# A change to a kernel

A Trainium2 kernel in raw Bass. Each change is traced through the code before it is run; then its result is given, and at the end why.

## The inputs

From the reference program:

~~~python
D_MODEL = 1024
BATCH = 1
SEQ = 256
DEPTH = 2
N_MEM = 256
XA_HEADS = 4
XA_HD = D_MODEL // XA_HEADS
W_A = D_MODEL
H_A = 8
HD_A = W_A // H_A
CONV_A = 4
C_RG = 8.0
W_B = D_MODEL // 2
POOL_WINDOWS = (2, 4, 8, 16)
G_B = len(POOL_WINDOWS)
HD_B = W_B // G_B
IN_AB = 2 * W_A + W_B
OUT_AB = W_A + W_B
CONV_C = 31
D_FF = 3 * D_MODEL
CONV_F = 3
EPS = 1e-6
N_EVEN = (DEPTH + 1) // 2
N_ODD = DEPTH // 2
DEPTH_2 = 1
HEAD_DIM = 64
BLOCK = 128
DIL_PATTERNS = ((128, 1), (512, 4), (2048, 16))
N_DIL_GROUPS = 3
DIL_HEADS_PER_GROUP = 8
DIL_HEADS = N_DIL_GROUPS * DIL_HEADS_PER_GROUP
DIL_WIDTH = DIL_HEADS * HEAD_DIM
DIL_MERGED = DIL_HEADS_PER_GROUP * HEAD_DIM
SWA_WINDOW = 128
SWA_Q_HEADS = 16
SWA_KV_HEADS = 2
SWA_Q_WIDTH = SWA_Q_HEADS * HEAD_DIM
SWA_KV_WIDTH = SWA_KV_HEADS * HEAD_DIM
IN_WIDTHS = (DIL_WIDTH, DIL_WIDTH, DIL_WIDTH, SWA_Q_WIDTH, SWA_KV_WIDTH, SWA_KV_WIDTH, D_MODEL, D_MODEL)
IN_WIDTH = sum(IN_WIDTHS)
MOE_GROUPS = 4
EXPERTS_PER_GROUP = 8
def setup_inputs(seed=0):
    out = dict(first_inputs(seed))
    for name, value in second_inputs(seed + 1).items():
        if name != "x":
            out[name + "_2"] = value
    return out
def setup_inputs(seed=0):
    import zlib
    import numpy as np
    out = dict(_drawn_inputs(seed))
    spreads = {}
    factors = {'a_gate_x_b': 8.0,
     'a_gate_a_b': 8.0,
     'c_norm': 8.501,
     'c_b_pw1': 14.597,
     'c_ln_b': 7.907,
     'c_b_pw2': 2.7,
     'xa_norm': 8.0,
     'xa_mem_norm': 6.512,
     'f_dw_b': 8.106,
     'b_group_2': 8.0,
     'b_router_2': 2.939,
     'c_dw_b': 8.0,
     'c_ln_g': 3.129}
    for name, (base, spread) in spreads.items():
        noise = np.random.default_rng([zlib.crc32(name.encode()), seed]).standard_normal(out[name].shape)
        drawn = base * np.exp(spread * noise) if base else spread * noise
        out[name] = __import__('jax').numpy.asarray(drawn.astype(out[name].dtype))
    for name, factor in factors.items():
        out[name] = (out[name] * factor).astype(out[name].dtype)
    return out
~~~

## The kernel

This version passes the check below. Parts that the changes do not touch are left out, as marked.

~~~python
from contextlib import ExitStack, contextmanager
import numpy as np
import concourse.bass as bass
from concourse import mybir
F32 = mybir.dt.float32
F32R = mybir.dt.float32r
ACT = mybir.ActivationFunctionType
ALU = mybir.AluOpType
AX = mybir.AxisListType
P = 128
T = 256
TT = T // P
D = 1024
KC = D // P
SLAB = 1024
EPS = 1e-6
NEG = -1e30
FF = 3 * D
FJ = FF // P
NE = 32
DE = 512
CAP = 64
# ... lines 23 to 33 left out
SPLIT = 4
# ... lines 35 to 53 left out
C0, _n = {}, 0
for _name, _k in COLS:
    C0[_name] = _n
    _n += _k
NCOL = _n
# ... lines 59 to 153 left out
class At:
    def __init__(self, base, step=0, i=None):
        self.base, self.step, self.i = base, step, i
    def __add__(self, k):
        return At(self.base + k, self.step, self.i)
    def of(self, f):
        a = f(self.base)
        if self.i is None:
            return a
        return self.i * (f(self.base + self.step) - a) + a
class Program:
    def __init__(self, eng, chain):
        self.eng, self.chain, self.count, self.last, self.before = eng, chain, {}, None, []
    def done(self, ins, sem=None):
        sem = self.chain if sem is None else sem
        if self.last is not None:
            self.before = self.before[-1:] + [(self.last, self.count[self.last.name])]
        ins.then_inc(sem, 1)
        base, k = self.count.get(sem.name, (None, 0))
        self.count[sem.name] = (base, k + 1)
        self.last = sem
    def fence(self, back=0):
        if self.last is not None:
            sem, (base, k) = self.before[-back] if back else (self.last, self.count[self.last.name])
            self.eng.wait_ge(sem, k if base is None else base + k)
# ... lines 179 to 181 left out
        before = {s.name: self.count.get(s.name, (None, 0))[1] for s in raised}
# ... lines 183 to 191 left out
        self.last = last
def program(nc, stream, cols_in, konst_in, masks_in, x_in, mem_in, router_in, out):
    ctx = ExitStack()
    with ctx:
        first_free = (nc.sbuf_base + 63) // 64 * 64
        def sb(name, where, at_kb, shape, dt=F32):
            return nc.alloc_sbuf_tensor_at(name, shape, dt, offset=first_free + OFF[where] + int(at_kb * KB))
        sems = {}
        def S(name):
            if name not in sems:
                sems[name] = ctx.enter_context(nc.semaphore(name))
            return sems[name]
# ... lines 204 to 216 left out
        cols = sb("cols", "cols", 0, [P, NCOL])
# ... lines 218 to 243 left out
        hf = sb("hf", "arena", 8, [P, KC, T])
        htok_hi = sb("h_by_token_hi", "arena", 0, [P, TT, D], F32R)
        htok_lo = sb("h_by_token_lo", "arena", 16, [P, TT, D], F32R)
        onehot = sb("onehot", "arena", 24, [P, 2, TT, 4 * CAP], F32R)
        silu = sb("silu", "arena", 28, [P, DE])
        hide = sb("hidden_e", "arena", 30, [P, DE])
        ht = sb("hidden_turned", "arena", 32, [P, DE // P, 2 * CAP])
# ... lines 251 to 253 left out
        zeros = sb("zeros", "arena", 44, [P, T], F32R)
        xg = sb("gathered", "ah", 0, [P, 2, KC, 4, CAP])
# ... lines 256 to 263 left out
        idle = max(HALF, S0["moe"] - SHORT1)
# ... lines 265 to 267 left out
        rk = sb("router_konst", "konst", 0.5, [P, KC * 36 + P + CAP])
        rw = rk[:, 0:KC * 36].rearrange("p (k n) -> p k n", k=KC)
        until = rk[:, KC * 36:KC * 36 + P]
        slot_no = rk[:, KC * 36 + P:KC * 36 + P + CAP]
        place = sb("place", "konst", 2.5, [P, TT, NE])
        gates = sb("gates", "konst", 2.75, [P, TT, NE])
        chosen = sb("chosen", "konst", 3, [P, TT, NE])
        slot_gate = sb("slot_gate", "konst", 3.25, [P, 2])
# ... lines 276 to 282 stand in the diff
        parts = sb("mean_parts", "tmp", 4.5, [P, T])
        rstd_b = sb("rstd_b", "tmp", 5.5, [P, T])
        sm = sb("small", "tmp", 6.5, [P, 128])
        ms, rcol, mhalf = sm[:, 0:2], sm[:, 2:4], sm[:, 4:6]
        ms_first, ms_final, r_final = sm[:, 80:82], sm[:, 82:84], sm[:, 84:86]
# ... lines 288 to 295 left out
        pw = [ctx.enter_context(nc.psum_tensor(f"pw{n}", [P, 512], F32)) for n in range(4)]
        acc = [ctx.enter_context(nc.psum_tensor(f"acc{n}", [P, 512], F32)) for n in range(4)]
        def acc_of(n):
            return acc[n // 2][:, (n % 2) * T:(n % 2) * T + T]
        def wout_of(n):
            return pw[n // 2][:, (n % 2) * T:(n % 2) * T + T]
        def col(name, n=0, step=0, i=None):
            if i is None:
                return cols[:, C0[name] + n:C0[name] + n + 1]
            return cols[:, bass.ds(i * step + (C0[name] + n), 1)]
# ... lines 306 to 329 left out
        def wait_expert(eng, s):
            m = s + -S0["moe"]
# ... lines 332 to 337 left out
            n |= 1
            if n < KC - 1:
                eng.wait_ge(acc_full, (KC - 1) * ACCS[phase] + n + 1)
            else:
                wait_slab(eng, At(S0[phase] + dict(PHASES)[phase] - 1))
# ... lines 343 to 349 stand in the diff
            return acc[1 + c % 3]
        def expert_at(n):
            return n % 2, n // 2
        def gu_slab(p):
            return S0["moe"] + (24 * p - 8 if p else 0)
# ... lines 355 to 362 left out
        def per_trip(p, i):
            return At(p, 4 if i is not None else 0, i)
        def score_bank(m, g, e):
            if m > 4:
                return pw[e]
            return acc[2 * ((g if m < 4 else 1) % 2) + e]
# ... lines 369 to 380 left out
        def _(sp):
# ... lines 382 to 398 left out
            def shift_out(lo, hi, dst, landed):
                n = T + CONV_C - TURNS + 1
                sp.wait_ge(S("glu_out"), hi)
                for turn in range(TURNS):
                    for b in range(P // 32):
                        sp.dma_start(dst[32 * turn:32 * turn + 32, :, b, :],
                                     hpad[32 * b:32 * b + 32, lo:hi, turn:turn + n]).then_inc(landed, 16)
# ... lines 406 to 431 left out
            def load_expert(m, d):
                n = m.base % RING
                if m.base >= RING:
                    wait_slab(sp, m + (S0["moe"] - RING))
# ... lines 436 to 439 left out
                elif RAW - idle + 4 <= n < RAW + 4:
                    wait_split(sp, At(max(s for s in range(S0["moe"]) if slot_of(s) == n - (RAW - idle) - 4)))
                elif n == RAW + 4:
                    wait_slab(sp, At(S0["moe"] - 1))
# ... lines 444 to 457 left out
            sp.wait_ge(S("overflow_known"), 1)
# ... lines 459 to 471 left out
        def _(act):
# ... lines 473 to 492 left out
            act.dma_start(cols[:], cols_in).then_inc(S("cols_in"), 16)
# ... lines 494 to 601 left out
            def glu(name, J):
                base = S0[name]
                def step(j, i=None):
                    def slab(kind):
                        return At(glu_slab(base, J, kind, j), 12 if i is not None else 0, i)
                    jj = At(j, 4 if i is not None else 0, i)
                    if j != 1:
                        split(slab("g") + AHEAD)
                    split(slab("u") + AHEAD)
                    if j == 0:
                        split(slab("u") + (1 + AHEAD))
                    act.wait_ge(S("ffn_conv"), (jj + 1).of(lambda n: n + ffn0(name)))
                    A.done(act.activation(cf[:, j % 2, :], cf[:, j % 2, :], ACT.Gelu_apprx_tanh), S("ffn_act"))
                    if 2 <= j < J - 1:
                        split(At(slab("u").base + 1 + AHEAD, 12 if i is not None else 0, i))
                    act.wait_ge(S("ffn_hidden"), (jj + 1).of(lambda n: n + ffn0(name)))
                    A.done(act.activation(yh[:, j % 4, :], hid[:, j % 2, :], ACT.Copy), S("ffn_hid_hi"))
                    if j == J - 1:
                        split(slab("u") + (1 + AHEAD))
# ... lines 621 to 675 left out
            squares(x, lambda c: wait_new_x(act, "f1", c), "both")
# ... lines 677 to 732 left out
            act.dma_start(rk[:], router_in).then_inc(S("router_in"), 16)
# ... lines 734 to 736 left out
            row_splits("wout")
            squares(x, lambda c: wait_new_x(act, "wout", c))
            act.wait_ge(rstd_ready, NORMS["moe"] + 1)
            for j in range(4):
                act.wait_ge(S("h_turned"), j + 1)
                A.done(act.activation(htok_hi[:, j // 2, 512 * (j % 2):512 * (j % 2) + 512], pw[j][:, :], ACT.Copy,
# ... lines 743 to 760 stand in the diff
                    wait_slab(act, At(gu_slab(p + 1) + 23, 96 if i is not None else 0, i) if p + 1 < PAIRS_E
                              else At(NSLAB - 1))
                A.done(act.activation(ye_hi[:, 512 * h:512 * h + 512], pw[2 + h][:, :], ACT.Copy), S("expert_out_hi"))
            def turned_out(p):
                act.wait_ge(S("hidden_turned"), (p + 1).of(lambda n: n))
# ... lines 766 to 770 left out
            def period(p, i):
# ... lines 772 to 777 left out
                if p < 14:
                    gather_out(At(4 + 2 * p, 8 if i is not None else 0, i))
                    gather_out(At(5 + 2 * p, 8 if i is not None else 0, i))
                back_out(pp)
                wait_slab(act, At(gu_slab(p) + 15, 96 if i is not None else 0, i))
# ... lines 783 to 787 left out
            moe_schedule(A, {S("expert_out_hi"): 8, S("hidden_turned_out"): 4, S("gathered_out"): 8,
# ... lines 789 to 795 left out
            act.wait_ge(S("overflow_known"), 1)
# ... lines 797 to 808 left out
            squares(x, lambda c: wait_new_x(act, "moe", c))
        @block.gpsimd
        def _(pool):
# ... lines 812 to 830 left out
            for n in range(20):
# ... lines 832 to 835 left out
                if n in (7, 10, 13, 16):
# ... lines 837 to 839 left out
                    for j in range(g + 1):
                        d, dst = 1 << j, t[2 + j % 2][:]
# ... lines 842 to 863 left out
            def glu(name, J):
                base = S0[name]
                def step(j, i=None):
                    st = 12 if i is not None else 0
                    g = At(glu_slab(base, J, "g", j), st, i)
                    jj = At(j, 4 if i is not None else 0, i)
                    if j != 1:
                        split(g + AHEAD)
                    split(g + (1 + AHEAD))
                    if j == 0:
                        rstd(name)
                    if j != 1 and j < J - 1:
                        split(g + (2 + AHEAD))
                    pool.wait_ge(S("ffn_hid_hi"), (jj + 1).of(lambda n: n + ffn0(name)))
                    G.done(pool.tensor_tensor(yl[:, j % 4, :], hid[:, j % 2, :], yh[:, j % 4, :].bitcast(F32),
                                              ALU.subtract), S("ffn_hid_lo"))
                    if j == J - 1:
                        split(g + (2 + AHEAD))
# ... lines 882 to 912 left out
        def _(dve):
# ... lines 914 to 950 left out
            def take_sums(phase, bias=None, sums=acc_of):
                for c in range(KC):
# ... lines 953 to 958 left out
                    if bias is None:
                        ins = dve.tensor_tensor(x[:, c, :], sums(c), x[:, c, :], ALU.add)
                    else:
                        ins = dve.scalar_tensor_tensor(x[:, c, :], acc_of(c), col(bias, c), x[:, c, :],
                                                       ALU.add, ALU.add)
                    V.done(ins, acc_out)
            def col_out(name, n, dst, scale=None, by=None, slab=None):
                u = USE0[name] + n
                wait_slab(dve, At(S0[name] + (n if slab is None else slab)))
                b = pw[u % 4][:, 0:T]
                if by is None:
                    ins = dve.tensor_copy(dst, b)
                elif scale is None:
                    ins = dve.tensor_tensor(dst, b, by, ALU.mult)
                else:
                    ins = dve.scalar_tensor_tensor(dst, b, scale, by, ALU.mult, ALU.mult)
                V.done(ins, empty_v)
            dve.memset(ones[:], 1.0).then_inc(S("ones"), 1)
# ... lines 977 to 1154 left out
            def glu(name, J):
                base, l = S0[name], name[-1]
                def step(j, i=None):
                    st, st4 = (12, 4) if i is not None else (0, 0)
                    g = At(glu_slab(base, J, "g", j), st, i)
                    jj = At(j, st4, i)
                    u = USE0[name] + 2 * j
                    if j == 1:
                        norm_take(name, rstd_b[:])
                        gate(0, At(0), At(base), None)
                        up(0, At(0), At(base + 1), USE0[name] + 1)
                    if j != 1 and j < J - 1:
                        split(g + AHEAD)
                    if j >= 1:
                        gate(j, jj, g, i)
                    if j == J - 1:
                        split(g + AHEAD)
                    split(g + (1 + AHEAD))
                    if j == 0:
                        norm_parts(name)
                        norm_mean(name)
                        norm_diag(name)
                    if j >= 1:
                        up(j, jj, g + 1, u + 1)
                    if j == J - 1:
                        dve.wait_ge(S("ffn_hid_lo"), j + 1 + ffn0(name))
                    if j != 1:
                        split(g + (2 + AHEAD))
# ... lines 1183 to 1380 left out
            for m in range(NH + 1):
# ... lines 1382 to 1399 left out
                elif m < NH:
# ... lines 1401 to 1404 left out
                    for qt in range(TT):
                        V.done(dve.tensor_tensor(esink4[:, 2 * qt:2 * qt + 2], nmax4[:, 2 * qt:2 * qt + 2],
                                                 sink_pair(cols[:, C0["sinks"]:C0["sinks"] + 16], m), ALU.add),
# ... lines 1408 to 1415 left out
                    V.done(dve.tensor_tensor(den4, den4, esink4, ALU.add))
                    V.fence()
                    V.done(dve.reciprocal(rec4, den4))
# ... lines 1419 to 1431 left out
            def mixed_low(c):
                dve.wait_ge(S("mixed_hi"), c + 1)
                V.done(dve.scalar_tensor_tensor(yl[:, c, :], gt[:, c, :], 0.5, yh[:, c, :].bitcast(F32),
                                                ALU.mult, ALU.subtract), S("mixed_lo"))
            for c in range(KC):
                branch_out("brs", 8, [c])
                V.fence()
                V.done(dve.tensor_tensor(gt[:, c, :], gt[:, c, :], gt[:, 8 + c, :], ALU.add), S("mixed"))
                if c:
# ... lines 1441 to 1513 stand in the diff
                for q in range(TT):
                    at = place[:, q, 4 * g.base:4 * g.base + 4] if g.i is None else \
                        place[:, q, bass.ds(g.i * (4 * g.step) + 4 * g.base, 4)]
                    V.done(dve.tensor_tensor(onehot[:, g.base % 2, q, :].rearrange("p (e s) -> p e s", e=4),
# ... lines 1518 to 1525 stand in the diff
                V.done(dve.tensor_tensor(ye_lo[:, w], pw[2 + h][:, :], ye_hi[:, w].bitcast(F32), ALU.subtract),
                       S("expert_out_lo"))
            def period(p, i):
                pp = per_trip(p, i)
                if p >= 2:
                    y_lo(pp + -2, 0)
                    y_lo(pp + -2, 1)
                if p % 2 == 0 and p < 14:
                    make_onehot(At(p // 2 + 1, 2 if i is not None else 0, i))
                dve.wait_ge(S("slots_turned_out"), (pp + 1).of(lambda n: n))
                for e in range(2):
                    sl = slice(CAP * e, CAP * e + CAP)
# ... lines 1538 to 1545 left out
            moe_schedule(V, {S("expert_out_lo"): 8, S("hidden_done"): 4, S("slot_gates"): 8, S("onehot"): 4},
# ... lines 1547 to 1552 left out
            over = dve.value_load(overflow[0:1, 0:1], min_val=0, max_val=1)
            with dve.If(over > 0):
                dve.wait_ge(S("scattered"), PAIRS_E - 1 + KC)
                for q in range(TT):
                    dve.tensor_scalar(gates[:, q, :], gates[:, q, :], rcol[:, q:q + 1], None, ALU.mult) \
                        .then_inc(S("dense_gates"), 1)
                for c in range(KC):
                    dve.tensor_scalar(dense_h[:, c, :], x[:, c, :], col("g_ffn", c), None, ALU.mult) \
# ... lines 1561 to 1568 left out
                dve.wait_ge(S("dense_down"), NE + 2)
# ... lines 1570 to 1579 left out
        def _(pe):
# ... lines 1581 to 1587 left out
            def sq_sums(name, bank=0, weights=None):
                for c in range(KC):
                    pe.wait_ge(sq_ready, KC * sq_no(name) + max(c, 2 * bank + 1) + 1)
                    rows = slice(32 * (c % 4), 32 * (c % 4) + 32)
                    last = pe.matmul(acc[bank][rows, 0:T], ones[:, 0:32] if weights is None else weights[:, c, :],
                                     sq[:, c, :], start=(c < 4), stop=(c >= 4),
                                     skip_group_check=True)
                last.then_inc(stat_full, 1)
            def norm_column(name, bank=0):
                pe.wait_ge(parts_ready, NORMS[name] + 1)
                for q in range(TT):
                    last = pe.matmul(acc[bank][:, q:q + 1], parts_of(name)[:, q * P:q * P + P], ones[:, 0:1], start=True, stop=True)
                last.then_inc(col_full, 1)
# ... lines 1601 to 1605 left out
            def drain(u):
                for who, sem in (("v", empty_v), ("a", empty_a)):
                    if u and emptied(u - 1, who):
                        pe.wait_ge(sem, emptied(u - 1, who))
            def col_slab(s, u, hi, lo, wait_n=None, first_ready=None):
                wait_split(pe, s)
                if wait_n is not None:
# ... lines 1613 to 1667 left out
            def row_slab(s, k, first, last, sums=acc_of, free=None):
                wait_split(pe, s)
                for n in range(KC):
                    if free:
                        free(n)
                    ins = tile3(sums(n), s, n, yh[:, k, :], yl[:, k, :], first and n % 2 == 0, last,
                                skip_group_check=True)
                    if last and n < KC - 1:
                        ins.then_inc(acc_full, 1)
                ins.then_inc(slab_done, 1)
# ... lines 1678 to 1685 left out
            def value_slab(s, kk, banks, hi, lo, between=None):
                wait_split(pe, s)
                slot = s.base % SPLIT
                for e in range(2):
                    k, w = 2 * kk + e, slice(e * 512, e * 512 + 512)
                    for q in range(TT):
                        dst, tk = banks[q][:, :], slice(q * P, q * P + P)
# ... lines 1693 to 1698 left out
            def values(s0, u0, hi, lo, half, hook=None, between=None):
                for q in range(TT):
                    wait_emptied(pe, u0 + 2 * half + q - 4)
                for kk in range(4):
                    value_slab(At(s0 + 4 * half + kk), kk, [pw[(u0 + 2 * half + q) % 4] for q in range(TT)], hi, lo,
                               between)
                    if hook:
                        hook(kk)
# ... lines 1707 to 1711 left out
            def conv():
                pe.wait_ge(acc_out, KC * ACCS["pw2"])
                pe.wait_ge(rstd_b_ready, NORMS["c"] + 1)
                for c in range(KC):
# ... lines 1716 to 1721 left out
                    for j in range(STEPS):
                        for b in range(P // 32):
                            w = (j * 4 + b) * 32
                            ins = pe.matmul(conv_acc(c)[32 * b:32 * b + 32, 0:T], raw[:, slot_of(s.base), w:w + 32],
                                            shifted(c)[:, b, TURNS * j:TURNS * j + T], start=(j == 0),
                                            stop=(j == STEPS - 1), skip_group_check=True)
                    ins.then_inc(slab_done, 1)
# ... lines 1729 to 1787 left out
            def glu(name, J):
# ... lines 1789 to 1798 left out
                def step(j, i=None):
                    st, st4 = (12, 4) if i is not None else (0, 0)
                    g, jj = At(glu_slab(base, J, "g", j), st, i), At(j, st4, i)
                    if j == 0:
                        lead(name, name, name)
                    if j >= 2:
                        bank_free(j, jj, "g")
                        col_slab(g, u0 + 2 * j, ah, al)
                        bank_free(j, jj, "u")
                    if j >= 1:
                        col_slab(g + 1, u0 + 2 * j + 1, ah, al, None, spread_at(name) if j == 1 else None)
                    if j >= 2:
                        if j == 2:
                            pe.wait_ge(acc_out, KC * ACCS[name])
                            pe.wait_ge(rstd_b_ready, NORMS[name] + 1)
                        row(j - 2, jj + -2, g + 2)
# ... lines 1815 to 1824 left out
            pe.wait_ge(S("ones"), 1)
# ... lines 1826 to 1918 left out
            for q in range(TT):
                wait_emptied(pe, u + q - 4)
                dst, slot, tk = pw[(u + q) % 4][:, 0:P], s.base % SPLIT, slice(q * P, q * P + P)
# ... lines 1922 to 1949 left out
            def scores(m, g):
# ... lines 1951 to 1957 left out
                for qt in range(TT):
                    for e in range(2):
                        qc, kc, half = heads_at(kind, heads_of(m)[e], g)
                        last = pe.matmul(score_bank(m, g, e)[:, keys_of(qt)], q2[half:half + 64, qc, qt * P:qt * P + P],
                                         k2[half:half + 64, kc, 0:P * (qt + 1)], start=True, stop=True,
                                         skip_group_check=True)
# ... lines 1964 to 2026 left out
                    if m != 7:
                        fill(m, 0)
                    mix2(m - 1, 0)
                    fill(m, 0 if m == 7 else 1)
            fill(NH, 2)
# ... lines 2032 to 2047 stand in the diff
                    last = pe.transpose(pw[j][:, n * P:n * P + P],
# ... lines 2049 to 2069 stand in the diff
                    for e in range(2):
                        rows = slice(CAP * e, CAP * e + CAP)
                        ins = pe.matmul(pw[bank + h][rows, :], stationary(e),
                                        ring[(s.base + e - S0["moe"]) % RING][:, 512 * h:512 * h + 512], start=first, stop=last,
                                        skip_group_check=True)
                        if h == 1:
                            ins.then_inc(slab_done, 1)
# ... lines 2077 to 2081 left out
            def turn_slots(p):
                w = slice(2 * CAP * (p.base % 2), 2 * CAP * (p.base % 2) + 2 * CAP)
                hot = [onehot[:, p.base // 2 % 2, q, w].bitcast(F32) for q in range(TT)]
                for q in range(TT):
                    pe.transpose(pw[3][:, q * P:q * P + P], hot[q], ident[:])
                for q in range(TT):
                    g = gates[:, q, 2 * p.base:2 * p.base + 2] if p.i is None else \
                        gates[:, q, bass.ds(p.i * (2 * p.step) + 2 * p.base, 2)]
                    last = pe.matmul(pw[3][:, T:T + 2], hot[q], g, start=(q == 0), stop=(q == 1))
                last.then_inc(S("slots_turned"), 1)
            def zero_sums(first):
                for c in range(KC):
                    last = pe.matmul(acc_of(c), zeros[:, 0:P], zeros[:], start=(first and c % 2 == 0),
                                     stop=not first, skip_group_check=True)
                return last
            def scatter(p, i):
# ... lines 2098 to 2102 left out
                for c in range(KC):
                    if ending and c % 4 == 0:
                        pe.wait_ge(S("expert_out_lo"), 2 * p + 1 + c // 4)
                    for part in (ye_hi, ye_lo):
                        last = pe.matmul(acc_of(c), part[:, c * P:c * P + P], back[:, p % 2, :],
                                         start=False, stop=(p == PAIRS_E - 1 and part is ye_lo),
                                         skip_group_check=True)
                    if ending and c < KC - 1:
                        last.then_inc(S("scattered"), 1)
                last.then_inc(S("scattered"), 1)
            def down(p, s0, i):
                for k in range(DE // P):
                    both(At(s0 + 2 * k, 96 if i is not None else 0, i),
                         lambda e: ht[:, k, CAP * e:CAP * e + CAP], 2, k == 0, k == DE // P - 1)
            def period(p, i):
# ... lines 2118 to 2126 stand in the diff
                        if p >= 2:
                            pe.wait_ge(S("expert_out_lo"), pp.of(lambda n: 2 * n - 2))
                        else:
                            pe.wait_ge(S("gathered_out"), 6)
                        turn(pp + -1)
                    if k == 2 and p == 1:
# ... lines 2133 to 2135 left out
                    if k == 3 and p < 14:
                        if p % 2 == 0:
                            pe.wait_ge(S("onehot"), pp.of(lambda n: n + 4))
                        if p:
                            pe.wait_ge(S("slot_gates"), pp.of(lambda n: 2 * n))
                        gather(At(4 + 2 * p, 8 if i is not None else 0, i))
                    if k == 4 and p < 14:
                        if p >= 1:
                            pe.wait_ge(S("hidden_turned_out"), pp.of(lambda n: n))
                        gather(At(5 + 2 * p, 8 if i is not None else 0, i))
# ... lines 2146 to 2151 stand in the diff
                    if p < 14:
                        pe.wait_ge(S("gathered_out"), pp.of(lambda n: 2 * n + 6))
# ... lines 2154 to 2164 stand in the diff
                for p in range(2, 6):
                    period(p, i)
            period(14, None)
            period(15, None)
            last_p = PAIRS_E - 1
            pe.wait_ge(S("expert_out_lo"), 2 * last_p)
# ... lines 2171 to 2175 left out
            over = pe.value_load(overflow[0:1, 0:1], min_val=0, max_val=1)
            with pe.If(over > 0):
# ... lines 2178 to 2180 left out
                with pe.Fori(0, NE) as i:
# ... lines 2182 to 2195 left out
                    for k in range(DE // P):
                        for c in range(KC):
                            last = pe.matmul(acc_of(c), raw[:, 8 + k, c * P:c * P + P], dense_turned[:, k, :],
                                             start=False, stop=False, skip_group_check=True)
# ... lines 2200 to 2237 left out
def _layout(i):
    a = {k: np.asarray(v) for k, v in i.items()}
    w_in = a["ab_w_in"][0]
    gates = np.zeros((4, P, SLAB), np.float32)
# ... lines 2242 to 2250 left out
    w2 = a["w_in_2"][0]
# ... lines 2252 to 2261 left out
    both = np.concatenate([a["w_e_gate_2"][0], a["w_e_up_2"][0]], 2).reshape(NE, KC, P, SLAB)
# ... lines 2263 to 2272 left out
    cols = {"ab_norm": _channels(a["ab_norm"][0]), "a_conv_w": _taps(a["a_conv_w"][0]),
# ... lines 2274 to 2293 left out
    konst = np.concatenate([np.eye(P), np.broadcast_to(inv, (P, 4 * T))], 1).astype(np.float32)
# ... lines 2295 to 2304 left out
    router = np.concatenate([a["w_group_2"][0], a["w_router_2"][0]], 1).reshape(KC, P, 36).transpose(1, 0, 2)
    router = np.concatenate([router.reshape(P, -1), np.triu(np.ones((P, P), np.float32)),
# ... lines 2307 to 2321 left out
~~~

## The check

Each version is built for the chip and then run in the instruction-level simulator with its race detector on. The run must end, and the outputs must be finite and agree with the reference within bounds. A version can fail by a data race, a semaphore race, a deadlock, NaN or inf, wrong values, a read of memory that it has not written, or a refusal by the build. The simulator fills memory that was never written with NaN and refuses most reads of bytes that still belong to an earlier tile.

## Change 1, to the kernel above

~~~diff
--- before.py
+++ after.py
@@ -276,7 +276,8 @@
         most = sb("most", "konst", 3.375, [P, 1])
         overflow = sb("overflow", "konst", 3.5, [P, 1], mybir.dt.int32)
         lg = sb("logits", "konst", 5, [P, TT, 36])
-        rt = sb("router_tmp", "konst", 5.5, [P, TT, 60])
+        rt = sb("router_tmp", "konst", 5.5, [P, TT, 8])
+        pick = sb("router_pick", "konst", 5.5625, [P, 224])
         ones = sb("ones", "tmp", 0, [P, P])
         t = [sb(f"t{n}", "tmp", 0.5 + n, [P, T]) for n in range(5)]
         diag = sb("diag", "tmp", 4.5, [P, TT, P])
@@ -343,7 +344,7 @@
         def wait_new_x(eng, phase, c):
             eng.wait_ge(acc_out, KC * ACCS[phase] + c + 1)
         def gather_bank(j):
-            return j if j < 4 else 3 - j % 2
+            return (acc[0], acc[3], acc[1], acc[2])[j] if j < 4 else pw[3 - j % 2]
         def shifted(c):
             return shifted0[:, c, :, :] if c < EARLY_C else shifted1[:, c - EARLY_C, :, :]
         def conv_acc(c):
@@ -743,18 +744,18 @@
                                       scale=rcol[:, j // 2:j // 2 + 1]), S("h_turned_hi"))
             def router_exps():
                 for q in range(TT):
-                    act.wait_ge(S("group_max"), q + 1)
+                    act.wait_ge(S("group_max"), 1)
                     A.done(act.activation(rt[:, q, 4:8], lg[:, q, 0:4], ACT.Exp, bias=rt[:, q, 0:1],
                                           accum_out=rt[:, q, 1:2]))
                 for q in range(TT):
-                    act.wait_ge(S("expert_gap"), q + 1)
+                    act.wait_ge(S("expert_gap"), 1)
                     A.done(act.activation(rt[:, q, 2:3], rt[:, q, 3:4], ACT.Exp), S("expert_exp"))
             router_exps()
             def gather_out(j):
                 act.wait_ge(S("gathered"), (j + 1).of(lambda n: n))
                 k = 2 * (j.base % 4)
                 A.done(act.activation(xg[:, j.base // 4 % 2, k:k + 2, :, :],
-                                      pw[gather_bank(j.base)][:, :].rearrange("p (k e s) -> p k e s", k=2, e=4),
+                                      gather_bank(j.base)[:, :].rearrange("p (k e s) -> p k e s", k=2, e=4),
                                       ACT.Copy), S("gathered_out"))
             def y_hi(p, i, h):
                 if h == 0:
@@ -1441,73 +1442,82 @@
                     mixed_low(c - 1)
             mixed_low(KC - 1)
             splits(S0["wout"], 8)
+            def field(lo, hi):
+                return pick[:, lo:hi]
+            def halves(lo, hi):
+                return pick[:, lo:hi].rearrange("p (q n) -> p q n", q=TT)
+            prod, gmask, count, sel = field(0, 64), halves(64, 72), field(72, 88), halves(88, 104)
+            f1, sel2, f2, both_picks = halves(104, 120), halves(120, 136), halves(136, 152), halves(152, 168)
+            new8, new4 = field(168, 184), field(184, 192)
+            top, m1, m2, w1 = (halves(192 + 2 * n, 194 + 2 * n) for n in range(4))
+            gw, w2, weighed = halves(200, 202), halves(202, 204), halves(204, 220)
+            gmx, gsum, e2, gap = (rt[:, :, n:n + 1] for n in range(4))
+            dve.wait_ge(S("router_in"), 16)
+            V.done(dve.tensor_tensor(rw, rw, cols[:, C0["g_ffn"]:C0["g_ffn"] + KC].unsqueeze(2)
+                                     .broadcast_to([P, KC, 36]), ALU.mult), S("router_gained"))
+            V.done(dve.memset(zeros[:].bitcast(F32), 0.0), S("zeros"))
+            V.done(dve.memset(field(168, 192), 1.0))
+            V.fence()
+            V.done(dve.memset(new8.rearrange("p (q n) -> p q n", q=TT)[:, :, 0:1], 0.0))
+            V.done(dve.memset(new4.rearrange("p (q n) -> p q n", q=TT)[:, :, 0:1], 0.0))
             take_sums("wout", None, wout_of)
-            V.fence()
-            for c in range(KC):
+            def h_chunk(c):
+                if c == 0:
+                    V.fence()
                 V.done(dve.tensor_scalar(hf[:, c, :], x[:, c, :], col("g_ffn", c), None, ALU.mult), S("h_ready"))
+            for c in range(KC - 1):
+                h_chunk(c)
             norm_parts("moe")
+            h_chunk(KC - 1)
             norm_mean("moe")
-            def each(op, sem=None):
-                for q in range(TT):
-                    V.fence(1)
-                    V.done(op(q), sem)
-            def first_of(dst, values, top, count):
-                each(lambda q: dve.tensor_scalar(dst(q), values(q), top(q), None, ALU.is_equal))
-                each(lambda q: dve.tensor_tensor_scan(count(q), ones[:, 0:count(q).free_size()], dst(q), 0.0,
-                                                      ALU.mult, ALU.add))
-                each(lambda q: dve.tensor_scalar(count(q), count(q), 1.0, None, ALU.is_equal))
-                each(lambda q: dve.tensor_tensor(dst(q), dst(q), count(q), ALU.mult))
-            def tmp(a, b):
-                return lambda q: rt[:, q, a:b]
-            gmx, gsum, e2, gap, gmask = tmp(0, 1), tmp(1, 2), tmp(2, 3), tmp(3, 4), tmp(8, 12)
-            m1, m2, w1, gw, sel = tmp(12, 13), tmp(13, 14), tmp(14, 15), tmp(15, 16), tmp(16, 24)
-            f1, f2, sel2, w2, top, count = tmp(24, 32), tmp(32, 40), tmp(40, 48), tmp(48, 49), tmp(49, 50), tmp(50, 58)
+            def wide(ap, n):
+                return ap.broadcast_to([P, TT, n])
+            def step(ins, sem=None):
+                V.done(ins, sem)
+                V.fence()
+            def first_of(dst, values, best, fresh, n):
+                step(dve.tensor_tensor(dst, values, wide(best, n), ALU.is_equal))
+                run = count[:, 0:TT * n]
+                step(dve.tensor_tensor_scan(run, fresh, dst.rearrange("p q n -> p (q n)"), 0.0, ALU.mult, ALU.add))
+                step(dve.scalar_tensor_tensor(dst, run.rearrange("p (q n) -> p q n", q=TT), 1.0, dst,
+                                              ALU.is_equal, ALU.mult))
             def h_by_token_lo(j):
                 dve.wait_ge(S("h_turned_hi"), j + 1)
                 q, w = j // 2, slice(512 * (j % 2), 512 * (j % 2) + 512)
                 V.done(dve.scalar_tensor_tensor(htok_lo[:, q, w], pw[j][:, :], rcol[:, q:q + 1],
                                                 htok_hi[:, q, w].bitcast(F32), ALU.mult, ALU.subtract),
                        S("h_turned_lo"))
+            def by_group(ap):
+                return ap.rearrange("p q (g e) -> p q g e", g=4)
+            def each_expert(mask):
+                return mask.unsqueeze(3).broadcast_to([P, TT, 4, 8])
+            def each_group(picks):
+                return picks.unsqueeze(2).broadcast_to([P, TT, 4, 8])
             dve.wait_ge(S("router_full"), 1)
             dve.wait_ge(rstd_ready, NORMS["moe"] + 1)
             for q in range(TT):
                 V.done(dve.scalar_tensor_tensor(lg[:, q, :], acc[1][:, 64 * q:64 * q + 36], rcol[:, q:q + 1],
                                                 cols[:, C0["r_bias"]:C0["r_bias"] + 36], ALU.mult, ALU.add))
-            each(lambda q: dve.tensor_reduce(top(q), lg[:, q, 0:4], AX.X, ALU.max))
-            each(lambda q: dve.tensor_scalar(gmx(q), top(q), -1.0, None, ALU.mult), S("group_max"))
-            first_of(gmask, lambda q: lg[:, q, 0:4], top, lambda q: count(q)[:, 0:4])
-            each(lambda q: dve.tensor_scalar(sel(q), lg[:, q, 4:12], gmask(q)[:, 0:1], None, ALU.mult))
-            for g in range(1, 4):
-                each(lambda q: dve.scalar_tensor_tensor(sel(q), lg[:, q, 4 + 8 * g:12 + 8 * g],
-                                                        gmask(q)[:, g:g + 1], sel(q), ALU.mult, ALU.add))
-            each(lambda q: dve.tensor_reduce(m1(q), sel(q), AX.X, ALU.max))
-            first_of(f1, sel, m1, count)
-            each(lambda q: dve.scalar_tensor_tensor(sel2(q), f1(q), NEG, sel(q), ALU.mult, ALU.add))
-            each(lambda q: dve.tensor_reduce(m2(q), sel2(q), AX.X, ALU.max))
-            each(lambda q: dve.tensor_tensor(gap(q), m2(q), m1(q), ALU.subtract), S("expert_gap"))
-            first_of(f2, sel2, m2, count)
-            dve.wait_ge(S("expert_exp"), TT)
-            each(lambda q: dve.reciprocal(gw(q), gsum(q)))
-            each(lambda q: dve.tensor_scalar(w1(q), e2(q), 1.0, None, ALU.add))
-            each(lambda q: dve.reciprocal(w1(q), w1(q)))
-            each(lambda q: dve.tensor_tensor(w1(q), w1(q), gw(q), ALU.mult))
-            each(lambda q: dve.tensor_tensor(w2(q), w1(q), e2(q), ALU.mult))
-            each(lambda q: dve.tensor_scalar(f1(q), f1(q), w1(q), None, ALU.mult))
-            each(lambda q: dve.scalar_tensor_tensor(f1(q), f2(q), w2(q), f1(q), ALU.mult, ALU.add))
-            for g in range(4):
-                each(lambda q: dve.tensor_scalar(gates[:, q, 8 * g:8 * g + 8], f1(q), gmask(q)[:, g:g + 1], None,
-                                                 ALU.mult))
             V.fence()
-            V.done(dve.tensor_scalar(chosen[:], gates[:], 0.0, None, ALU.is_gt), S("chosen"))
-            V.done(dve.memset(zeros[:].bitcast(F32), 0.0), S("zeros"))
-            for j in range(2):
-                h_by_token_lo(j)
+            step(dve.tensor_reduce(top, lg[:, :, 0:4], AX.X, ALU.max))
+            V.done(dve.tensor_scalar(gmx, top, -1.0, None, ALU.mult), S("group_max"))
+            first_of(gmask, lg[:, :, 0:4], top, new4, 4)
+            step(dve.tensor_tensor(prod.rearrange("p (q g e) -> p q g e", q=TT, g=4), by_group(lg[:, :, 4:36]),
+                                   each_expert(gmask), ALU.mult))
+            step(dve.tensor_reduce(sel, prod.rearrange("p (q g e) -> p q e g", q=TT, g=4), AX.X, ALU.add))
+            step(dve.tensor_reduce(m1, sel, AX.X, ALU.max))
+            first_of(f1, sel, m1, new8, 8)
+            step(dve.scalar_tensor_tensor(sel2, f1, NEG, sel, ALU.mult, ALU.add))
+            step(dve.tensor_reduce(m2, sel2, AX.X, ALU.max))
+            V.done(dve.tensor_tensor(gap, m2, m1, ALU.subtract), S("expert_gap"))
+            first_of(f2, sel2, m2, new8, 8)
+            step(dve.tensor_tensor(both_picks, f1, f2, ALU.add))
+            V.done(dve.tensor_tensor(by_group(chosen), each_expert(gmask), each_group(both_picks), ALU.mult),
+                   S("chosen"))
+            h_by_token_lo(2)
             dve.wait_ge(S("places"), 1)
-            V.done(dve.tensor_tensor(place[:].rearrange("p q e -> p (q e)"), acc[2][:, 0:TT * NE],
-                                     chosen[:].rearrange("p q e -> p (q e)"), ALU.mult))
-            V.done(dve.tensor_reduce(most[:], acc[2][:, TT * NE:(TT + 1) * NE], AX.X, ALU.max))
-            V.fence()
-            V.done(dve.tensor_scalar(overflow[:], most[:], float(CAP), None, ALU.is_gt), S("overflow_known"))
+            step(dve.tensor_tensor(place[:].rearrange("p q e -> p (q e)"), acc[2][:, 0:TT * NE],
+                                   chosen[:].rearrange("p q e -> p (q e)"), ALU.mult))
             def make_onehot(g):
                 if g.base >= 2:
                     dve.wait_ge(S("slots_turned"), g.of(lambda n: 2 * n - 2))
@@ -1518,8 +1528,23 @@
                                              slot_no.unsqueeze(1).broadcast_to([P, 4, CAP]),
                                              at.unsqueeze(2).broadcast_to([P, 4, CAP]), ALU.is_equal), S("onehot"))
             make_onehot(At(0))
-            for j in range(2, 4):
+            dve.wait_ge(S("totals"), 1)
+            step(dve.tensor_reduce(most[:], acc[2][:, TT * NE:(TT + 1) * NE], AX.X, ALU.max))
+            V.done(dve.tensor_scalar(overflow[:], most[:], float(CAP), None, ALU.is_gt), S("overflow_known"))
+            for j in (0, 1, 3):
                 h_by_token_lo(j)
+            dve.wait_ge(S("expert_exp"), TT)
+            V.done(dve.reciprocal(gw, gsum))
+            step(dve.tensor_scalar(w1, e2, 1.0, None, ALU.add))
+            step(dve.reciprocal(w1, w1))
+            step(dve.tensor_tensor(w1, w1, gw, ALU.mult))
+            V.done(dve.tensor_tensor(w2, w1, e2, ALU.mult))
+            V.done(dve.tensor_tensor(f1, f1, wide(w1, 8), ALU.mult))
+            V.fence()
+            step(dve.tensor_tensor(f2, f2, wide(w2, 8), ALU.mult))
+            step(dve.tensor_tensor(weighed, f1, f2, ALU.add))
+            V.done(dve.tensor_tensor(by_group(gates), each_expert(gmask), each_group(weighed), ALU.mult),
+                   S("gates_made"))
             def y_lo(pp, h):
                 dve.wait_ge(S("expert_out_hi"), pp.of(lambda n: 2 * n + h + 1))
                 w = slice(512 * h, 512 * h + 512)
@@ -2032,16 +2057,22 @@
             for n in range(KC):
                 pe.wait_ge(S("mixed_lo"), n + 1)
                 row_slab(At(S0["wout"] + n), n, n == 0, n == KC - 1, wout_of)
+            pe.wait_ge(S("router_gained"), 1)
+            def router(c):
+                wait_new_x(pe, "wout", c)
+                for q in range(TT):
+                    last = pe.matmul(acc[1][:, 64 * q:64 * q + 36], x[:, c, q * P:q * P + P], rw[:, c, :],
+                                     start=(c == 0 and q == 0), stop=(c == KC - 1), skip_group_check=True)
+                return last
+            for c in range(4):
+                router(c)
             sq_sums("moe")
-            pe.wait_ge(S("router_in"), 16)
+            router(4)
+            router(5)
+            norm_column("moe")
+            router(6)
+            router(7).then_inc(S("router_full"), 1)
             pe.wait_ge(S("h_ready"), KC)
-            for q in range(TT):
-                for c in range(KC):
-                    last = pe.matmul(acc[1][:, 64 * q:64 * q + 36], hf[:, c, q * P:q * P + P], rw[:, c, :],
-                                     start=(c == 0), stop=(c == KC - 1))
-                if q == 0:
-                    norm_column("moe")
-            last.then_inc(S("router_full"), 1)
             pe.wait_ge(S("attn2_lo"), NH)
             for j in range(4):
                 for n in range(4):
@@ -2049,21 +2080,25 @@
                                         hf[:, 4 * (j % 2) + n, (j // 2) * P:(j // 2) * P + P], ident[:])
                 last.then_inc(S("h_turned"), 1)
             pe.wait_ge(S("chosen"), 1)
-            pe.matmul(acc[2][:, 0:NE], until, chosen[:, 0, :], start=True, stop=True)
-            pe.matmul(acc[2][:, NE:2 * NE], ones[:], chosen[:, 0, :], start=True, stop=False)
-            pe.matmul(acc[2][:, NE:2 * NE], until, chosen[:, 1, :], start=False, stop=True)
-            pe.matmul(acc[2][:, 2 * NE:3 * NE], ones[:], chosen[:, 0, :], start=True, stop=False)
-            pe.matmul(acc[2][:, 2 * NE:3 * NE], ones[:], chosen[:, 1, :], start=False, stop=True) \
-                .then_inc(S("places"), 1)
+            pe.matmul(acc[2][:, 0:TT * NE], until, chosen[:].rearrange("p q e -> p (q e)"), start=True, stop=False,
+                      skip_group_check=True)
+            pe.matmul(acc[2][:, NE:TT * NE], ones[:], chosen[:, 0, :], start=False, stop=True,
+                      skip_group_check=True).then_inc(S("places"), 1)
+            for q in range(TT):
+                last = pe.matmul(acc[2][:, TT * NE:(TT + 1) * NE], ones[:], chosen[:, q, :], start=False, stop=(q == 1),
+                                 skip_group_check=True)
+            last.then_inc(S("totals"), 1)
+            def gather_part(j, part, first, last):
+                for n in range(2):
+                    c = 2 * (j % 4) + n
+                    for q in range(TT):
+                        ins = pe.matmul(gather_bank(j)[:, n * T:n * T + T], part[:, q, c * P:c * P + P],
+                                        onehot[:, j // 4 % 2, q, :], start=(first and n == 0 and q == 0),
+                                        stop=(last and q == 1), skip_group_check=True)
+                return ins
             def gather(j):
-                for n in range(2):
-                    c = 2 * (j.base % 4) + n
-                    for q in range(TT):
-                        for part in (htok_hi, htok_lo):
-                            last = pe.matmul(pw[gather_bank(j.base)][:, n * T:n * T + T],
-                                             part[:, q, c * P:c * P + P], onehot[:, j.base // 4 % 2, q, :],
-                                             start=(q == 0 and part is htok_hi), stop=(q == 1 and part is htok_lo))
-                last.then_inc(S("gathered"), 1)
+                gather_part(j.base, htok_hi, True, False)
+                gather_part(j.base, htok_lo, False, True).then_inc(S("gathered"), 1)
             def both(s, stationary, bank, first, last):
                 wait_expert(pe, s)
                 for h in range(2):
@@ -2118,9 +2153,11 @@
                 pp = per_trip(p, i)
                 if p:
                     pe.wait_ge(S("hidden_done"), pp.of(lambda n: n))
-                if p % 2 == 0:
+                if p and p % 2 == 0:
                     pe.wait_ge(S("gathered_out"), pp.of(lambda n: 2 * n + 4))
                 for k in range(KC):
+                    if p == 0 and k % 2 == 0:
+                        pe.wait_ge(S("gathered_out"), k // 2 + 1)
                     both(At(gu_slab(p) + 2 * k, 96 if i is not None else 0, i),
                          lambda e: xg[:, p // 2 % 2, k, 2 * (p % 2) + e, :], 0, k == 0, k == KC - 1)
                     if k == 1 and p >= 1:
@@ -2146,6 +2183,8 @@
                     if k == 5:
                         if p < 14:
                             pe.wait_ge(S("gathered_out"), pp.of(lambda n: 2 * n + 5))
+                        if p == 0:
+                            pe.wait_ge(S("gates_made"), 1)
                         turn_slots(pp)
                 if p >= 1:
                     pe.wait_ge(S("hidden_turned_out"), pp.of(lambda n: n))
@@ -2154,11 +2193,16 @@
                     pe.wait_ge(S("slots_turned_out"), (pp + 1).of(lambda n: n))
                     pe.wait_ge(S("slot_gates"), (pp + 1).of(lambda n: 2 * n))
                     down(p - 1, gu_slab(p) + 16, i)
-            pe.wait_ge(S("h_turned_lo"), 4)
             pe.wait_ge(S("zeros"), 1)
+            pe.wait_ge(S("h_turned_hi"), 4)
             pe.wait_ge(S("onehot"), 2)
             for j in range(4):
-                gather(At(j))
+                if j == 3:
+                    pe.wait_ge(S("overflow_known"), 1)
+                gather_part(j, htok_hi, True, False)
+            for j in range(4):
+                pe.wait_ge(S("h_turned_lo"), 2 if j < 2 else 4)
+                gather_part(j, htok_lo, False, True).then_inc(S("gathered"), 1)
             period(0, None)
             period(1, None)
             with pe.Fori(0, 3) as i:
~~~

### Trace

1. Hunks in order.
 - Buffers: `rt` shrinks to [P,TT,8]; new `pick` [P,224] at konst 5.5625.
 - `gather_bank` returns tensors: acc[0], acc[3], acc[1], acc[2] for j<4, pw[3 - j%2] after.
 - ACT: `group_max` and `expert_gap` are waited at 1; `gather_out` uses the new bank.
 - DVE: `rw` scaled in place (`router_gained`), `zeros` and scan masks set early, `hf` chunks reordered around `norm_parts`, routing done for both q at once, `chosen` before gates, `totals` and `gates_made` new, `h_by_token_lo` in order 2, 0, 1, 3.
 - PE: router matmuls on `x` into acc[1], interleaved with the norm; places and totals in acc[2] with separate semaphores; gather split into hi and lo parts.
 - PE period: p=0 waits `gathered_out` per k; `gates_made` before `turn_slots`.

2. Space. `rt` now takes 2*8*4 = 64 bytes, 5.5 to 5.5625 KB, and `pick` 896 bytes, up to 6.4375 KB. The old `rt` ended at 5.97 KB. Nothing printed shares the extra bytes; the tenants declared in lines 218 to 243 and the region size are left out. The same holds for the earlier `zeros` memset at arena 44. Both stay open on unseen lines.

3. `pick` fields: the four pairs are 192-200, `gw` 200-202, `w2` 202-204, `weighed` 204-220. None overlap. The 1.0 memset of 168-192 is fenced before the two 0.0 memsets, and many fences precede the scans.

4. Scan restart: `fresh` is 0 at each q's first element, so run = 0*state + dst restarts for q=1. For 8 experts, index 8 of `new8` is 0; for 4 groups, index 4 of `new4` is 0. `run == 1` times `dst` keeps the first maximum only. Each step is fenced, which answers the Trainium skill's warning in its VectorE page that a same-engine read-after-write is not safe without a semaphore.

5. Selection values: `prod` zeroes the other groups, so the sum over g is the chosen group's logits. `sel2` adds NEG at f1. `both_picks` is 0 or 1, so `chosen` is a mask. The DVE operands have three free dimensions at most and one PSUM input at most.

6. ACT handshake: one `group_max` increment follows both `gmx` values, and one `expert_gap` both gaps. ACT still raises `expert_exp` twice; DVE waits TT=2 before `gsum` and `e2`. `w1`, `w2`, `f1`, `f2`, `weighed` are each fenced before their reader. `gates_made` is waited by PE before p=0's `turn_slots`. This closes.

7. Router on PE: `router_gained` covers rw, `wait_new_x` each x chunk. Only c=0, q=0 has start, clearing acc[1]'s bits; q=1 at c=0 overwrites and later ones add. The gain moved from hf to rw gives the same product. The wout sums sit in pw, so acc[1] has no wout reader. `norm_column` waits `parts_ready`, which DVE raises after `stat_full` from `sq_sums` issued earlier. No cycle.

8. Gather lo: j=0 reads c=0,1 and j=1 reads c=2,3, so columns 0-511 of both q, written by `h_by_token_lo` 0 and 2. DVE's order is 2, 0, 1, 3, so count 2 covers them; count 4 covers the rest. hi parts start each bank once; lo parts accumulate. Four different banks hold the four open groups.

9. Banks in period 0: gate and up write pw[0] and pw[1], last read by `h_by_token_lo` 0 and 1. PE has waited `h_turned_lo` 4 before the lo part of j=2, and `h_turned_hi` 4 before the hi parts. This closes. At k=0,2,4,6 the waits are 1,2,3,4, matching chunks 2j and 2j+1.

10. acc[2]: PE issues
 `pe.matmul(acc[2][:, 0:TT * NE], until, ...)`,
 `pe.matmul(acc[2][:, NE:TT * NE], ones[:], chosen[:, 0, :], ...).then_inc(S("places"), 1)`,
 then at once, with no wait, two matmuls into `acc[2][:, TT * NE:(TT + 1) * NE]`, the last raising `totals`.
 The sums are right: columns 0-63 get the prefix counts, 32-63 also q=0's total, and 64-95 overwrite on clear bits and then add.

11. Question: what orders DVE's first read against the totals? DVE runs `h_by_token_lo(2)`, `dve.wait_ge(S("places"), 1)`, then reads `acc[2][:, 0:TT * NE]` into `place`. `places` reaches 1 on the second matmul. The third and fourth may still be writing columns 64-95. Columns are disjoint, but `acc[2]` is a [P,512] fp32 tensor, exactly one 2 KiB bank, and all four quadrants are touched by both sides.

12. The Trainium skill's PSUM page says that a TensorE write and a VectorE read in one bank and quadrant at the same time raise `PSUM_COLLISION`, disjoint columns included, and that the guard must be per bank. Before the change the only increment sat on the last matmul of the bank. The kernel's own wait for sums has `n |= 1`, making a reader wait for both halves of a bank. The new `places` wait lacks that protection.

13. Can another edge close it? `h_by_token_lo(2)` needs only `h_turned_hi` 3, raised by ACT from transposes earlier than `chosen`; it delays DVE by one 512-element instruction but orders nothing after the totals. `totals` is waited only after `make_onehot(At(0))`. PE does not wait on DVE between the second and third matmuls. So no edge exists. In time the delay may keep the two apart, but a detector that follows semaphores sees an unordered pair.

14. The later reuse is guarded: `overflow_known` is waited before the hi part of j=3 writes acc[2], after DVE's last read of it. acc[0], acc[1] and acc[3] are covered by `onehot` 2, raised after DVE's stat and logit reads. The later `zero_sums` follows `gathered_out` as far as the printed lines go: p=1, k=1 waits 6.

15. Deadlock check: DVE's `overflow_known` needs only `totals`; PE's hi part of j=3 needs `overflow_known`; DVE's lo 0, 1, 3 need `h_turned_hi`; DVE's `expert_exp` needs ACT, which needs `expert_gap`, already raised. No cycle.

16. Weighing: values, counts and reuse trace clean. The one fault on printed lines is the acc[2] bank, where the totals matmuls and DVE's `place` read are unordered. It fails if bank conflicts are judged by ordering; if judged by actual overlap, the filler instruction may hide it. The unseen tenants of konst and arena add a smaller risk of the same kind. The forecast is a data race by PSUM bank conflict.

Verdict before the run: it fails with a data race (chance of passing: 36 in 100).

### Result

The version failed with a data race.

~~~text
PsumBankConflict: PSUM bank conflict (core 0): DVE READ(acc2) and the earlier PE WRITE(acc2) both use PSUM bank 6, partitions 0-31, and nothing orders them: the earlier instruction is PE instruction #8306 and engine DVE is only synchronized with PE instructions through #8304.
Prior Instruction I-14271 :  PE Matmult out=[dt.float32@acc2_set+64:[[512, 128], [1, 32]]] in=[dt.float32@chosen_112_set+32:[[64, 128], [1, 32]], dt.float32@ones_119_set:[[128, 128], [1, 128]]] start_tensor_calc=False stop_tensor_calc=True tile_size=(128, 128) tile_position=(0, 0)  update:S[totals]++1
Current Instruction I-6885 : DVE TensorTensor wait:S[places]>=1 out=[dt.float32@place_110_set:[[64, 128], [1, 64]]] in=[dt.float32@acc2_set:[[512, 128], [1, 64]], dt.float32@chosen_112_set:[[64, 128], [1, 64]]] op=AluOpType.mult  update:S[vector_chain]++1
~~~

## Trying a fix

Steps 10 to 13 found this fault: the DVE read of `acc2` waits only for `places`, ordering it through PE #8304, while the `totals` matmul #8306 writes bank 6 unordered. The totals must start after that read; `onehot` 2 already proves it finished.

~~~diff
--- before.py
+++ after.py
@@ -2085,8 +2085,4 @@
             pe.matmul(acc[2][:, NE:TT * NE], ones[:], chosen[:, 0, :], start=False, stop=True,
                       skip_group_check=True).then_inc(S("places"), 1)
-            for q in range(TT):
-                last = pe.matmul(acc[2][:, TT * NE:(TT + 1) * NE], ones[:], chosen[:, q, :], start=False, stop=(q == 1),
-                                 skip_group_check=True)
-            last.then_inc(S("totals"), 1)
             def gather_part(j, part, first, last):
                 for n in range(2):
@@ -2197,4 +2193,8 @@
             pe.wait_ge(S("h_turned_hi"), 4)
             pe.wait_ge(S("onehot"), 2)
+            for q in range(TT):
+                last = pe.matmul(acc[2][:, TT * NE:(TT + 1) * NE], ones[:], chosen[:, q, :], start=False, stop=(q == 1),
+                                 skip_group_check=True)
+            last.then_inc(S("totals"), 1)
             for j in range(4):
                 if j == 3:
~~~

DVE fences the `place` read before raising `onehot` twice, so both totals matmuls now follow it. The `totals` wait comes after `make_onehot(At(0))`, so no cycle forms, and `overflow_known` still guards the bank's reuse. The accumulate bits and sums stay as they were. The remaining risk is a later fault that the stop hid, in the new gather banks, the period waits or an unseen tenant of `pick`; it is moderate. Chance of passing: 79 in 100.

The patched version passed the check.

The pass confirms that starting both totals matmuls after `onehot` 2 removes the conflict; the patched version was not run on a chip. It cures the fault and keeps the early `place` read. The try's "must" is too strong: a DVE wait for `totals` before the `place` read would also order the pair, but it would give up the early read. It gives up the totals' overlap with that read and with `make_onehot(At(0))`, and `overflow_known` and the hi part of j=3 depend on the later totals. No printed line shows the slip elsewhere. The tenants of `pick` stay unread.

## Why change 1 failed

The deciding rule, from the Trainium skill's PSUM page, is that order between engines is needed per bank and quadrant, not per column. Before the change one increment, on the last matmul into the bank, covered the read.

The results on a chip could be harmed: the PSUM page reports an error and mostly wrong reads when such accesses overlap. No chip run is given (not run).

The trace in hindsight. The forecast of the trace was right, and steps 11 to 13 decided it. The result settles the doubt in step 16, "if judged by actual overlap": the message says "nothing orders them", so ordering was judged. Step 2 left the tenants of konst and arena open on left-out lines. In step 7 the claim about `parts_ready` rests on the left-out body of `norm_parts`, and in step 14 the reuse by `zero_sums` rests on a left-out call. The patched version keeps the new `pick` and the early `zeros` unchanged, and it passed.

To carry over. When one completion semaphore for a PSUM bank is split so that a reader may start earlier, check that each later matmul into that bank and quadrant, even in other columns, is ordered against the read; if one is not, start it after that read, behind a wait that proves the read finished, or let the reader wait for it, or give its output another bank and recheck who reuses both.
